# A change to a kernel

A Trainium2 kernel in raw Bass. Each change is traced through the code before it is run; then its result is given, and at the end why.

## The inputs

From the reference program:

~~~python
D_MODEL = 1024
BATCH = 1
SEQ = 512
DEPTH = 1
DEC_BATCH = 8
DEC_SEQ = 4
PAST_LEN = 1024
PAGE_SIZE = 128
GLA_HEADS = 4
GLA_DK = 64
GLA_DV = 128
GLA_GATE_RANK = 16
GLA_TAU = 16.0
GLA_CHUNK = 16
GLA_WIDTH = GLA_HEADS * GLA_DV
NSA_HEADS = 8
NSA_KV_GROUPS = 2
NSA_REP = NSA_HEADS // NSA_KV_GROUPS
NSA_DH = 64
NSA_WIDTH = NSA_HEADS * NSA_DH
KV_WIDTH = NSA_KV_GROUPS * NSA_DH
CMP_STRIDE = 16
CMP_LEN = 2 * CMP_STRIDE
SEL_BLOCK = 64
SEL_PER = SEL_BLOCK // CMP_STRIDE
SEL_TOP_N = 16
WINDOW = 512
Q_BLOCK = 64
D_FF = 2816
CONV_W = 3
RMS_EPS = 1e-6
BIG = 1e30
IN_SIZES = (GLA_HEADS * GLA_DK, GLA_HEADS * GLA_DK, GLA_WIDTH, GLA_GATE_RANK, GLA_WIDTH,
            NSA_WIDTH, KV_WIDTH, KV_WIDTH, KV_WIDTH, KV_WIDTH, KV_WIDTH, KV_WIDTH, 3 * NSA_HEADS)
D_IN = sum(IN_SIZES)
kernel_name = "hymba_gla_nsa_convffn_step"
~~~

The reference program's inputs, by name, type and shape:

~~~text
x_prompt: float32 [1, 512, 1024]
x_sample: float32 [8, 4, 1024]
cache_kv: float32 [1, 80, 128, 4, 2, 64]
cache_win: float32 [1, 8, 512, 2, 2, 64]
state_gla: float32 [1, 8, 4, 64, 128]
state_conv: float32 [1, 8, 2, 2816]
page_table: int32 [8, 8]
c_prompt: float32 [1, 1024]
c_sample: float32 [8, 1024]
norm1: float32 [1, 1024]
norm2: float32 [1, 1024]
w_ada: float32 [1, 1024, 6144]
b_ada: float32 [1, 6144]
w_in: float32 [1, 1024, 2856]
w_gla_a: float32 [1, 16, 256]
b_gla_a: float32 [1, 256]
gla_norm: float32 [1, 512]
q_norm: float32 [1, 64]
kc_norm: float32 [1, 64]
ks_norm: float32 [1, 64]
kw_norm: float32 [1, 64]
w_ck: float32 [1, 32, 64, 64]
w_cv: float32 [1, 32, 64, 64]
nsa_norm: float32 [1, 512]
w_out: float32 [1, 1024, 1024]
w_up: float32 [1, 1024, 2816]
w_gate: float32 [1, 1024, 2816]
conv_w: float32 [1, 3, 2816]
conv_b: float32 [1, 2816]
w_down: float32 [1, 2816, 1024]
~~~

## The kernel

This version passes the check below. Parts that the changes do not touch are left out, as marked.

~~~python
import math
from contextlib import ExitStack
import numpy as np
import concourse.bass as bass
from concourse import mybir
F32 = mybir.dt.float32
I32 = mybir.dt.int32
F32R = mybir.dt.float32r
ALU = mybir.AluOpType
ACT = mybir.ActivationFunctionType
AX = mybir.AxisListType
P = 128
D = 1024
KD = D // P
SEQ = 512
NB = 8
TS = 4
NS = NB * TS
TURNS = 2
SPT = NB // TURNS
PR = SPT * 8 * TS
TOK = SEQ + NS
HALF = TOK // 2
QT = SEQ // P
# ... lines 25 to 28 left out
H = 4
DK = 64
DV = 128
CH = 16
NCH = P // CH
G = 2
R = 4
DH = 64
# ... lines 37 to 46 left out
SEQS = 1 + NB
BAND = 32
# ... lines 49 to 78 left out
def constant_columns():
    at, cols = 0, {}
    for name, width in (("ident", P), ("eps", 1), ("fold", BAND), ("tri", P), ("tri16", P), ("stri", NS), ("stri16", NS),
                        ("seqmask", NB), ("dist", SEQ), ("cbias", QT * G * R * 32), ("cmask", QT * 32),
# ... lines 83 to 89 left out
STATES = EC + NB * 2 * DV
def constants():
# ... lines 92 to 97 left out
    put("ident", np.eye(P))
# ... lines 99 to 108 left out
    b, s = np.arange(NS) // TS, np.arange(NS) % TS
# ... lines 110 to 113 left out
    row, turn_seq = np.arange(PR) % NS, np.arange(PR) // NS
    rs, rt = slope[row // TS][:, None], (row % TS)[:, None]
# ... lines 116 to 118 left out
    seen = (col[None, None] // TS == its) & (col % TS <= rt[:, :, None])
    put("nbias", np.where(seen, rs[:, :, None] * (rt[:, :, None] - col % TS), BIG).reshape(PR, -1))
# ... lines 121 to 123 left out
    g = np.arange(PR) // (R * TS)
    put("group", (g[:, None] == g[None]) & (row[:, None] % TS == row[None] % TS))
    put("seqmask", b[:, None] == np.arange(NB)[None])
# ... lines 127 to 133 left out
        self.eng, self.sem, self.base, self.n, self.i, self.per = eng, sem, 0, 0, None, 0
# ... lines 135 to 138 left out
        at = self.base + self.n
        self.eng.wait_ge(self.sem, at if self.i is None else self.i * self.per + at)
    def link(self, ins):
        self.mark(ins)
        self.settle()
    def enter(self, i, per):
        self.base, self.n, self.i, self.per = self.base + self.n, 0, i, per
# ... lines 146 to 148 left out
def hybrid_layer(nc, A, out, cst):
    scr_gate = nc.dram_tensor("scr_gate", (SPT, G * R, TS, 3, TURNS), F32, kind="Internal").ap()
    with ExitStack() as ctx:
# ... lines 152 to 157 left out
        bank = [twin[n][:, h, :] for n, h in ((0, 0), (0, 1), (1, 0), (1, 1), (2, 0), (3, 0), (3, 1), (2, 1))]
        wide = twin[3]
        span = [b[:, :, :].rearrange("p h n -> p (h n)")[:, 512 - HALF:512 - HALF + TOK] for b in twin]
        shapes = {
# ... lines 162 to 164 left out
            "gr": [P, H, TOK],
# ... lines 166 to 173 left out
        def rounded(ap):
            return bass.AP(tensor=same_place[ap.tensor.name], offset=ap.offset, ap=ap.ap)
# ... lines 176 to 186 left out
        gss = sb("gss", [P, TILES, H + 1])
        table = sb("table", [1, NB * PAGES], I32)
        x = room[:, 14000:14000 + TILES * D].rearrange("p (t d) -> p t d", d=D)
        def at(a, *shape, rows=P):
            n = 1
            for s in shape:
                n *= s
            v = room[0:rows, a:a + n]
            if len(shape) == 2:
                return v.rearrange("p (a b) -> p a b", b=shape[1])
            if len(shape) == 3:
                return v.rearrange("p (a b c) -> p a b c", b=shape[1], c=shape[2])
            return v
        def const(name, rows=P):
            return cs[0:rows, CC[name][0]:CC[name][1]]
# ... lines 202 to 205 left out
        def per_seq(ap):
            return ap.rearrange("p (b t) -> p b t", t=TS) if len(ap.shape) == 2 \
                else ap.rearrange("p k (b t) -> p k b t", t=TS)
        ident, eps = const("ident"), const("eps")
        zf = z[:, :, :].rearrange("p a b -> p (a b)")
        rf = ring[:, :, :].rearrange("p a b -> p (a b)")
        cond, cexp = at(0, P, rows=SEQS * KD), at(1024, P, rows=SEQS * KD)
        frows = qk[0:20, :, :].rearrange("p a b -> p (a b)")[:, 0:DF]
        rows = at(9984, P, rows=74)
        xn, junk = at(4864, TILES, D), at(10112, D)
        kgain = at(13856, 2, DH)
        silu = [at(a, 2, TOK) for a in (10144, 11776)]
        srow = [at(1920 + 512 * n, 512) for n in range(2)]
        garow = at(768, 512)
        arow = [at(n, 512) for n in (1408, 256, 1408, 18608, 12832, 13344)]
        qn = [at(a, G * R * DH) for a in (4096, 4608, 5120, 11808, 12320)]
        sqj = [at(16560 + 512 * n, 512) for n in range(2)]
        gqk = at(3328, 4, TOK)
        gaT = at(5504, TOK, rows=17)
        la, lt = at(6048, TILES, 256), at(7328, TILES, 256)
        bT = at(8608, 2, TOK)
        qe, qg = at(9696, 2, SEQ), at(10720, 2, TOK)
        decay = [at(11808, NCH, P), at(6048, NCH, P)]
        keyc = [at(12832, NCH, P), at(7072, NCH, P)]
        ref = at(8096, 2, QT, NCH)
# ... lines 231 to 237 stand in the diff
        vm = [at(6048, 4, H * DV, rows=NS), at(9696, 4, H * DV, rows=NS)]
        wga = at(11264, 256, rows=17)
        wp = [rf[:, SLOT + 2048 * kv:SLOT + 2048 * (kv + 1)].rearrange("p (j e) -> p j e", j=CST) for kv in range(2)]
        praw = at(12128, 2, G, P)
        hb = at(0, 2 * R, SEQ)
        osq = [hb[:, 2 * r, :] for r in range(R)]
        pt = [[at(4096 + (2 * n + g) * PTW, PTW) for g in range(G)] for n in range(2)]
        cpt = at(10752, G, SEQ)
        kcn, ksq, krs = at(11776, 32), at(11808, 32), at(11840, 32)
        vcr = at(12000, P)
        csc = at(12128, QT, G * R * 32)
        cmn, crs = at(13152, QT * G * R), at(13184, QT * G * R)
        smn, srs, sfac = at(13216, 8), at(13224, 8), at(13232, 8)
        orr = z[:, 3, Z_Q:Z_Q + SEQ]
        ones = at(18432, P)
        sc = [z[:, n, Z_Q:Z_Q + SEQ] for n in range(4)] + [feat[:, n, 0:SEQ] for n in range(4)]
        kpage = [at(14336, 3072), rf[:, 0:3072]]
        kwin = [at(17408, 4, P), at(17920, 4, P), at(18608, 4, P)]
        def key_page(b, n):
# ... lines 257 to 276 left out
        xt, xst = at(8192, QT, D), at(12288, D, rows=NS)
# ... lines 278 to 281 left out
        ys = [at(18352 + n * P, P, rows=NS) for n in range(6)] + [zf[0:NS, 8672 + n * P:8672 + (n + 1) * P] for n in range(2)]
        act = at(0, FT, TOK)
        cv = zf[:, 0:2 * TOK].rearrange("p (a b) -> p a b", a=2)
        cin = zf[:, 1088:1088 + 2 * NB * 6].rearrange("p (a b) -> p a b", a=2)
# ... lines 286 to 306 left out
        def down_tile(s, k):
            c = k // KD
            low, high = down_part(s, c)
            w = slice((k - PARTS[c][0]) * P, (k - PARTS[c][0] + 1) * P)
# ... lines 311 to 327 left out
        ld_s0, vm_ok, sg_out, sg_ok = map(sem, ("ld_s0", "vm_ok", "sg_out", "sg_ok"))
# ... lines 329 to 361 left out
        def pt_home(u):
            r, br, t, g = ATT[u]
            first = pt[br][g][:, t * P:(t + 1) * P]
            return bass.AP(tensor=first.tensor, offset=first.offset, ap=[first.ap[0], [384, t + 1], [1, P]])
# ... lines 366 to 380 left out
        SPLIT = [ROWED[0]] + ROWED[2:]
# ... lines 382 to 424 left out
        def piece_home(p):
# ... lines 426 to 428 left out
            half = slice(w // 3 * 512, (w // 3 + 1) * 512)
            blocks = slice(w // 3 * 32, (w // 3 + 1) * 32)
# ... lines 431 to 449 left out
        def _(sp):
# ... lines 451 to 453 left out
            for name, first, n in (("norm1", 0, 8), ("norm2", 8, 8), ("b_ada", 16, 48), ("gla_norm", 66, 4)):
                sp.dma_start(rows[first:first + n, :],
                             A[name].rearrange("l (k p) -> (l k) p", p=P)).then_inc(ld_rows, 16)
            for name, row in (("kc_norm", 64), ("q_norm", 65)):
                for g in range(G):
                    sp.dma_start(rows[row:row + 1, g * DH:(g + 1) * DH], A[name]).then_inc(ld_rows, 16)
            nsa_rows = A["nsa_norm"].rearrange("l (g r d) -> (l r) g d", g=G, r=R)
            for g in range(G):
                sp.dma_start(rows[70:74, g * DH:(g + 1) * DH], nsa_rows[:, g, :]).then_inc(ld_rows, 16)
# ... lines 463 to 470 left out
            for n, item in enumerate(STREAM):
# ... lines 472 to 491 left out
                if n == 8:
                    sp.dma_start(s0, A["state_gla"].rearrange("l b (p hh) d e -> (l hh d) b p e", p=2)).then_inc(ld_s0, 16)
# ... lines 494 to 515 left out
            def load_keys(b, pages):
# ... lines 517 to 521 left out
                for n, page in enumerate(pages):
# ... lines 523 to 525 left out
                    sp.dma_start(key_page(b, n), cache[bass.ds(page, 1), :, 0:384].rearrange("a p c -> (a p) c")).then_inc(
# ... lines 527 to 535 left out
            for b in range(NB):
                load_keys(b, numbers.pop(b))
                if b < 2 or 3 <= b < NB - 2:
# ... lines 539 to 544 left out
            for n in range(KD):
# ... lines 546 to 555 left out
                col = slice(n * P, (n + 1) * P)
                sp.dma_start(slot[:, 0:H, :], w_out[0:H * DV, col].rearrange(
                    "(k p) n -> p k n", p=P)).then_inc(ld_w[s], 16)
                for g in range(G):
                    sp.dma_start(slot[g * DH:(g + 1) * DH, H:KD, :],
                                 w_out[H * DV + g * R * DH:H * DV + (g + 1) * R * DH, col].rearrange(
# ... lines 562 to 580 left out
            def store_result(n):
                sp.wait_ge(res_ok[n % 2], 2 * (n // 2) + 2)
                col = slice(n * P, (n + 1) * P)
# ... lines 584 to 597 left out
            sp.wait_ge(st_gate, 16 * NB)
# ... lines 599 to 603 left out
        def _(pool):
# ... lines 605 to 608 left out
            pool.dma_start(win_s[0, :, 0:WIN - TS].rearrange("b k a g d -> b (k a g d)"),
                           A["cache_win"][0, :, TS:WIN].rearrange("b k a g d -> b (k a g d)")).then_inc(st, 16)
# ... lines 611 to 619 left out
            for b in range(NB // 2):
                pool.tensor_scalar(vm[0][:, b, :], z[0:NS, QT, 0:H * DV], const("seqmask", NS)[:, b:b + 1], None,
                                   ALU.mult).then_inc(vm_ok, 1)
            pool.wait_ge(sg_out, 2)
            for b in range(NB // 2):
                pool.tensor_scalar(vm[1][:, b, :], z[0:NS, QT, 0:H * DV],
                                   const("seqmask", NS)[:, NB // 2 + b:NB // 2 + b + 1], None,
                                   ALU.mult).then_inc(vm_ok, 1)
            pool.wait_ge(o_ok, 2 * QT)
            pool.dma_start(out[6].rearrange("l b (p hh) d e -> (l b hh d) p e", p=2), S).then_inc(st_gla, 16)
            pool.wait_ge(gla_over, 1)
            pool.dma_start(out[7].rearrange("l b (p hh) d e -> (l hh d) b p e", p=2), s0).then_inc(st_gla, 16)
# ... lines 632 to 640 left out
            for b in range(NB):
                pool.dma_start(scr_gate[b % SPT, :, :, :, b // SPT].rearrange("h t j -> t j h"),
                               gates[b * TS:(b + 1) * TS, QT, :].rearrange("t (j h) -> t j h", j=3)).then_inc(st_gate, 16)
# ... lines 644 to 649 left out
            for b in range(NB):
                pool.dma_start(win_s[0, b, WIN - TS:WIN].rearrange("t a g d -> t (a g d)"),
                               z[b * TS:(b + 1) * TS, QT, Z_KW:Z_NG]).then_inc(st, 16)
            pool.wait_ge(st_gate, 16 * NB)
# ... lines 654 to 656 left out
            for t in range(TILES):
                m = ROWS[t]
                og = z[0:m, t, 0:512].rearrange("p (h d) -> p h d", d=DV)
                pool.tensor_tensor(og, og, spread(gss[0:m, t, 0:H], DV), ALU.mult).then_inc(hb_ok, 1)
# ... lines 661 to 665 left out
            for u in range(TURNS):
                ahead = [value_pages(SPT * u + s) for s in range(3)]
                for s in range(SPT):
# ... lines 669 to 680 left out
                    for n, page in enumerate(pages):
                        pool.dma_start(vpage[s][:, n, :],
                                       cache[bass.ds(page, 1), :, 384:512].rearrange("a p c -> (a p) c")).then_inc(ld_v, 16)
# ... lines 684 to 687 left out
            for n in range(KD):
                pool.wait_ge(w_high_ok, n + 1)
                pool.tensor_tensor(rounded(w_low[n % 2]), w_raw[n % 2], high_part(w_high[n % 2]), ALU.subtract).then_inc(w_split, 1)
                if n >= 3:
                    if n > 3:
                        pool.wait_ge(vm_ok, NB + n - 3)
                    square_sum(n - 2)
            pool.wait_ge(vm_ok, NB + KD - 3)
# ... lines 696 to 702 left out
            for s in range(2):
                pool.wait_ge(y_ok[s], H)
            src, dst = per_seq(hT[:, :, SEQ:TOK]), per_seq(feat[:, :, SEQ:TOK])
            pool.tensor_tensor(dst, src, spread(gain[:, :, 1:SEQS], TS), ALU.mult).then_inc(vm_ok, 1)
            pool.wait_ge(mx_act, TILES + 4 + KD)
            pool.wait_ge(vm_ok, NB + KD - 1)
            pool.tensor_tensor(feat[:, :, SEQ:TOK], feat[:, :, SEQ:TOK], among(hrs[:, SEQ:TOK], KD), ALU.mult).then_inc(vm_ok, 1)
            pool.wait_ge(vm_ok, NB + KD)
            pool.tensor_tensor(dst, dst, spread(mod[:, 3 * KD:4 * KD, 1:SEQS], TS), ALU.add).then_inc(vm_ok, 1)
# ... lines 712 to 719 left out
        def _(pe):
            def flip(dst, src, n=P):
                return pe.transpose(dst, src, ident[0:n, 0:n])
            pe.wait_ge(ld_const, 16)
            pe.wait_ge(ld_rows, 16 * 10)
            flip(bank[0][:, 0:74], rows, 74).then_inc(cols_t, 1)
            pe.wait_ge(cexp_ok, 2)
            flip(bank[1][:, 0:KD * SEQS], cexp, KD * SEQS).then_inc(cT_t, 1)
            def norm_columns(turn, first, last):
                for k in range(first, last):
# ... lines 730 to 733 left out
                    for t in range(QT):
                        ins = flip(norm_bank(k)[:, t * P:(t + 1) * P], xn[:, t, k * P:(k + 1) * P])
                    ins.then_inc(xn_t, 1)
            def norm_transposes(turn):
                pe.wait_ge(xn_ok, TILES * (turn + 1))
                norm_columns(turn, 0, 5)
                for k in range(KD):
                    last = flip(bank[6][:, k * NS:(k + 1) * NS], xn[0:NS, QT, k * P:(k + 1) * P], NS)
                last.then_inc(xn_t, 1)
            def ada_group(m):
# ... lines 744 to 751 left out
                for k in range(KD):
                    band = slice((k % 4) * BAND, (k % 4 + 1) * BAND)
                    last = pe.matmul(ada_bank(m)[band, :], cT[:, k, :], w[:, k, :],
                                     start=(k < 4), stop=(k >= 4), skip_group_check=True)
# ... lines 756 to 762 left out
            def unit_product(u):
# ... lines 764 to 777 left out
                elif kind == "t":
                    i, rows_ = SPLIT.index(n), slice(dst[1] * P, (dst[1] + 1) * P)
                    out_ = b[:, 0:width]
                    def low_weights(stop):
                        pe.wait_ge(u_split, i + 1)
                        for k in range(KD):
                            ins = pe.matmul(out_, rounded(qk[:, k, rows_]), rounded(w_in_raw(n, k)),
                                            start=False, stop=(stop and k == KD - 1))
                        return ins
                    def low_features(stop):
                        for k in range(KD):
                            pe.wait_ge(fl_ok, k + 1)
                            ins = pe.matmul(out_, rounded(feat[:, k, rows_]), rounded(w_in_high(n, k)),
                                            start=False, stop=(stop and k == KD - 1))
                        return ins
                    for k in range(KD):
                        pe.wait_ge(fh_ok, k + 1)
                        pe.wait_ge(u_high_ok, KD // 2 * i + k // 2 + 1)
                        pe.matmul(out_, rounded(qk[:, k, rows_]), rounded(w_in_high(n, k)), start=(k == 0), stop=False)
                    low_features(False)
                    last = low_weights(True)
                elif dst[0] == "gqk":
                    i, cols_ = SPLIT.index(n), slice(c0, c0 + width)
# ... lines 801 to 816 left out
            def sample_rows(r):
# ... lines 818 to 825 left out
                for k in range(KD):
                    band = slice((k % 4) * BAND, (k % 4 + 1) * BAND)
                    last = pe.matmul(bank[ROW_BANK[r]][band, 0:item[2] - c0], feat[:, k, SEQ:TOK], w[:, k, c0:item[2]],
                                     start=(k < 4), stop=(k >= 4), skip_group_check=True)
                last.then_inc(sr_out, 1)
            def gate_rows():
                n = ROWED[1]
                w = stream_slot(n)[:, 0:KD * 528].rearrange("p (k n) -> p k n", k=KD)
                for k in range(KD):
                    band = slice((k % 4) * BAND, (k % 4 + 1) * BAND)
                    last = pe.matmul(bank[4][band, :], w[:, k, 0:BAND], feat[:, k, 0:SEQ],
                                     start=(k < 4), stop=(k >= 4), skip_group_check=True)
# ... lines 838 to 856 left out
            for u in range(EARLY):
# ... lines 858 to 863 left out
                if u == 2:
                    pe.wait_ge(samp_ok, 1)
                    pe.wait_ge(ld_frows, 48)
                    for f in range(FT):
                        last = flip(bank[7][:, f * 20:(f + 1) * 20], frows[:, f * P:(f + 1) * P], 20)
# ... lines 869 to 894 left out
            unit_product(EARLY + 1)
            sample_rows(4)
            ada_group(4)
            pe.wait_ge(lag_ok, 2)
            for p in range(2):
                for t in range(QT):
                    pe.matmul(bank[4 + p][:, t * P:(t + 1) * P], la[:, t, p * P:(p + 1) * P], const("tri16"),
                              start=True, stop=True)
                last = pe.matmul(bank[6][:, p * NS:(p + 1) * NS], la[0:NS, QT, p * P:(p + 1) * P],
                                 const("stri16", NS), start=True, stop=True)
            last.then_inc(b_out, 1)
            unit_product(EARLY + 2)
            unit_product(EARLY + 3)
            ada_flip(4)
            pe.wait_ge(sr_ok, 6)
            ada_group(5)
            pe.wait_ge(glaq_ok, 1)
            for step in range(2 * QT):
                t, p, u = step // 2, step % 2, step % 2
                pe.wait_ge(keyc_ok, step + 1)
# ... lines 915 to 921 stand in the diff
                    ada_flip(5)
                    ada_group(6)
                if step == 6:
                    ada_flip(6)
                    pe.wait_ge(sr_ok, 7)
                    ada_group(7)
                unit_product(EARLY + 4 + step)
                if step == 4:
                    pe.wait_ge(mod_ok, 6)
                    sample_rows(5)
                pe.wait_ge(att_ok, step + 1)
                if step >= 1:
                    pe.wait_ge(o_ok, step)
                for hh in range(2):
                    part, head = slice(hh * DK, (hh + 1) * DK), 2 * p + hh
                    v = z[:, t, head * DV:(head + 1) * DV]
                    dst = bank[6 + hh][:, 0:P]
                    pe.matmul(dst, att[:, u, hh, :], v, start=True, stop=(t == 0))
                    if t:
                        pe.matmul(dst, qg[part, p, t * P:(t + 1) * P], S[part, p, :], start=False, stop=True)
                for hh in range(2):
                    part, head = slice(hh * DK, (hh + 1) * DK), 2 * p + hh
                    last = pe.matmul(bank[6][part, 2 * P:3 * P], kdT[:, u, part],
                                     z[:, t, head * DV:(head + 1) * DV], start=True, stop=True)
                last.then_inc(o_out, 1)
            for h in range(H):
                p, part = h // 2, slice((h % 2) * DK, (h % 2 + 1) * DK)
                pe.matmul(bank[4 + h % 2][0:NS, p * NS:(p + 1) * NS], kes[part, p, :], qg[part, p, SEQ:TOK],
                          start=True, stop=True)
            pe.wait_ge(o_ok, 2 * QT)
            for p in range(2):
                last = flip(bank[6][0:NS, p * P:(p + 1) * P], kds[:, p, :])
            last.then_inc(sg_out, 1)
# ... lines 955 to 978 stand in the diff
                pe.wait_ge(vm_ok, NB // 2 * (half + 1))
                if half:
                    pe.wait_ge(sg_ok, 4)
                for h in range(H):
                    p, part = h // 2, slice((h % 2) * DK, (h % 2 + 1) * DK)
                    last = pe.matmul(bank[4 + 2 * half + p][part, :], kdsT[:, p, part],
                                     vm[half][:, :, h * DV:(h + 1) * DV], start=True, stop=True)
                last.then_inc(sg_out, 1)
            pe.wait_ge(unit_act, 15)
            pe.wait_ge(unit_dve, 14)
            pe.wait_ge(mod_ok, 8)
            for j, (c, b) in enumerate(((Z_KC, 1), (Z_VC, 3))):
                for t in range(QT):
                    last = flip(bank[b][:, t * P:(t + 1) * P], z[:, t, c:c + P])
                last.then_inc(k_t, 1)
            ada_flip(8)
            pe.wait_ge(gla_over, 1)
            pe.wait_ge(qn_ok, TILES)
            for r in range(R):
                for t in range(QT):
                    last = flip(bank[4 + r][:, t * P:(t + 1) * P], qn[t][:, r * P:(r + 1) * P])
                last.then_inc(q_t, 1)
            for r in range(R):
                last = flip(bank[0][:, r * NS:(r + 1) * NS], qn[QT][0:NS, r * P:(r + 1) * P], NS)
            last.then_inc(q_t, 1)
            def compress(dst, kv, keys, first=0, last=CST):
                for j in range(first, last):
                    for g in range(G):
                        part = slice(g * DH, (g + 1) * DH)
                        ins = pe.matmul(dst(g), wp[kv][part, j, :], keys(part, j),
                                        start=(j == 0), stop=(j == CST - 1), skip_group_check=True)
                return ins
            def fold(dst, raw):
                for h in range(2):
                    for g in range(G):
                        ins = pe.matmul(dst(slice(g * DH, (g + 1) * DH)), ident[:, h * DH:(h + 1) * DH], raw(g, h),
                                        start=(h == 0), stop=(h == 1), skip_group_check=True)
# ... lines 1016 to 1018 left out
            def compressed(kv, b):
                for j in range(CST):
                    for g in range(G):
                        part, band_ = slice(g * DH, (g + 1) * DH), slice(j % 4 * BAND, (j % 4 + 1) * BAND)
                        ins = pe.matmul(bank[b + g][band_, 0:P], kT[part, kv, j:j + CST * 31 + 1:CST], wp[kv][part, j, :],
                                        start=(j < 4), stop=(j >= CST - 4), skip_group_check=True)
                ins.then_inc(cmp_pe, 1)
            def selected_columns(c, b):
                for t in range(QT):
                    last = flip(bank[b][:, t * P:(t + 1) * P], z[:, t, c:c + P])
# ... lines 1029 to 1034 left out
            for h in range(2):
                for g in range(G):
                    last = pe.matmul(bank[4][g * DH:(g + 1) * DH, 0:NCP], praw[:, 0, g, h * DH:(h + 1) * DH],
                                     const("fold")[:, h:h + NCP], start=(h == 0), stop=(h == 1), skip_group_check=True)
            last.then_inc(cmp_pe, 1)
            for g in range(G):
                for h in range(2):
                    for r in range(R):
                        last = pe.matmul(bank[7][r * 32:r * 32 + 32 - h, g * DH:(g + 1) * DH],
                                         const("fold")[:, h:32], praw[:, 1, g, h * DH:(h + 1) * DH],
                                         start=(h == 0), stop=(h == 1), skip_group_check=True)
# ... lines 1046 to 1054 left out
            for j, c in enumerate((Z_KS, Z_KW)):
                last = flip(bank[0][:, j * NS:(j + 1) * NS], z[0:NS, QT, c:c + P], NS)
            last.then_inc(k_t, 1)
            pe.wait_ge(cmp_dve, 4)
            for r in range(R):
                for g in range(G):
                    part = slice(g * DH, (g + 1) * DH)
                    last = pe.matmul(bank[4 + g][r * 32:(r + 1) * 32, :], kcn[part, :], qT[part, r, 0:SEQ],
                                     start=True, stop=True, skip_group_check=True)
            last.then_inc(cs_out, 1)
            pe.wait_ge(cpt_ok, 2)
            for g in range(G):
                for t in range(QT):
                    last = flip(bank[4 + g][:, t * P:(t + 1) * P], cpt[:, g, t * P:(t + 1) * P])
            last.then_inc(cs_out, 1)
            def block_turns():
                pe.wait_ge(cp_ok, 1)
                for g in range(G):
                    for t in range(QT):
                        last = flip(bank[6 + g][:, t * P:(t + 1) * P], csc[:, t, g * P:(g + 1) * P])
# ... lines 1075 to 1083 left out
            def weights(n):
                for u in (2 * n, 2 * n + 1):
# ... lines 1086 to 1089 left out
                    for k in range(t + 1):
                        last = flip(bank[4 + u % 2][:, k * P:(k + 1) * P], sc[u % 8][:, k * P:(k + 1) * P])
                    last.then_inc(t_out, 1)
            def block_values(r):
                if r >= 2:
                    pe.wait_ge(osq_ok, r - 1)
                for g in range(G):
                    pe.matmul(bank[6 + r % 2][g * DH:(g + 1) * DH, :], vcr[r * 32:(r + 1) * 32, g * DH:(g + 1) * DH],
                              cpt[r * 32:(r + 1) * 32, g, :], start=True, stop=False, skip_group_check=True)
            def values(r, br):
# ... lines 1100 to 1103 left out
                for k in range(QT):
                    for g in range(G):
                        last = pe.matmul(bank[6 + r % 2][g * DH:(g + 1) * DH, k * P:SEQ],
                                         z[:, k, v0 + g * DH:v0 + (g + 1) * DH],
                                         pt[br][g][:, k * 384 + k * P:k * 384 + SEQ],
                                         start=False, stop=(br == 1 and k == QT - 1), skip_group_check=True)
# ... lines 1110 to 1137 left out
            for k, n in enumerate((2, 3, 5, 6)):
                for t in range(QT):
                    last = flip(bank[n][:, t * P:(t + 1) * P], z[:, t, k * P:(k + 1) * P])
                last.then_inc(mg_t, 1)
            pe.wait_ge(mx_ok, 2)
            for k in range(H):
                last = flip(bank[7][:, k * NS:(k + 1) * NS], z[0:NS, QT, k * P:(k + 1) * P], NS)
            last.then_inc(mg_t, 1)
            def piece(p):
# ... lines 1147 to 1159 left out
                for n in range(4):
                    src = kwin[slot][:, n, :] if w == 6 else key_page(q, h * 4 + n)[:, w % 3 * P:(w % 3 + 1) * P]
                    last = flip(bank[b][:, n * P:(n + 1) * P], src)
                last.then_inc(dt_out, 1)
            def x_flips(k):
                if k in (2, 3):
                    pe.wait_ge(dt_act, TURNED + k - 1)
                if k < KD:
                    for t in range(QT):
                        last = flip(x_turned(k)[:, t * P:(t + 1) * P], xt[:, t, k * P:(k + 1) * P])
                else:
                    for c in range(KD):
                        last = flip(x_turned(k)[:, c * NS:(c + 1) * NS], xst[:, c * P:(c + 1) * P], NS)
                last.then_inc(dt_out, 1)
            def band(s):
                return slice(s * NS, (s + 1) * NS)
            def sample_turn(u, following):
# ... lines 1177 to 1186 left out
                else:
                    pe.wait_ge(mx_ok, H)
# ... lines 1189 to 1196 left out
                blocks = [lambda part, j: dTc[0][part, j], lambda part, j: dTc[1][part, j]]
# ... lines 1198 to 1203 left out
                fold(lambda part: bank[4][part, 0:SPT * NCS].rearrange("p (s n) -> p s n", s=SPT),
# ... lines 1205 to 1210 left out
                if not following:
                    flip(bank[0][:, 0:P], dacc[:, 0:P]).then_inc(mx_t, 1)
# ... lines 1213 to 1221 left out
                fold(lambda part: bank[3][part, 0:SPT * NCS].rearrange("p (s n) -> p s n", s=SPT),
# ... lines 1223 to 1229 left out
                for s in range(SPT):
                    last = flip(bank[2][0:NCS, s * P:(s + 1) * P], dvT[:, s, :])
                last.then_inc(da_pe, 1)
                pe.wait_ge(da_act, u * 4 + 3)
                for k in range(8):
                    flip(wide[:, k // 4, (k % 4) * PR:(k % 4 + 1) * PR], dsel[:, k * P:(k + 1) * P], PR)
                for k, src in enumerate((dsel[:, PAST:PAST + NS], dwin[:, WIN:WIN + NS], pc)):
                    flip(bank[3][0:src.shape[-1], k * PR:(k + 1) * PR], src, PR)
                pe.wait_ge(da_dve, u * 12 + 10)
                for k in range(4):
                    last = flip(bank[2][:, k * PR:(k + 1) * PR], dwin[:, k * P:(k + 1) * P], PR)
# ... lines 1241 to 1247 left out
                for k in range(8):
                    for s in range(SPT):
                        pe.matmul(bank[7][band(s), 0:P], dpt[:, k, band(s)], vpage[s][:, k, :],
                                  start=(k == 0), stop=False, skip_group_check=True)
                for s in range(SPT):
                    pe.matmul(bank[7][band(s), 0:P], dpt[0:NS, 12, band(s)], z[0:NS, QT, Z_VS:Z_VS + P],
                              start=False, stop=True, skip_group_check=True)
                for k in range(4):
                    for s in range(SPT):
                        pe.matmul(bank[7][band(s), P:2 * P], dpt[:, 8 + k, band(s)], vwin[s][:, k, :],
                                  start=(k == 0), stop=False, skip_group_check=True)
                for s in range(SPT):
                    pe.matmul(bank[7][band(s), P:2 * P], dpt[0:NS, 13, band(s)], z[0:NS, QT, Z_VW:Z_VW + P],
                              start=False, stop=True, skip_group_check=True)
                for s in range(SPT):
                    last = pe.matmul(bank[7][band(s), 2 * P:3 * P], dpt[0:NCS, 14, band(s)], dvc[:, s, :],
                                     start=True, stop=True, skip_group_check=True)
# ... lines 1265 to 1271 left out
            flip(bank[2][:, 0:P], dacc[:, P:2 * P]).then_inc(mx_t, 1)
# ... lines 1273 to 1282 left out
            def product(first, n, halfway):
# ... lines 1284 to 1288 left out
                behind(pe, y_ok[s], H * first + n // 2)
                for half in (slice(0, HALF), slice(HALF, TOK)):
                    if half.start:
                        halfway()
                    for k in range(FT if first else KD):
# ... lines 1294 to 1299 left out
                        else:
                            w = slice(k * P, (k + 1) * P)
# ... lines 1302 to 1305 left out
            def result_flips(n):
                s = n % 2
                pe.wait_ge(y_ok[s], H + n // 2 + 1)
                behind(pe, res_ok[s], 2 * (n // 2))
                for t in range(QT):
                    flip(bank[4 + s][:, t * P:(t + 1) * P], hT[:, n, t * P:(t + 1) * P])
                flip(bank[6 + s][0:NS, 0:P], hT[:, n, SEQ:TOK]).then_inc(yt_out, 1)
            def tail_flips(a, b):
                for f in range(a, b):
                    if f == 4 * QT:
                        pe.wait_ge(ut_ok, 2)
                    last = flip(bank[4 + (f // 4) % 4][0:18, (f % 4) * P:(f % 4 + 1) * P], utail[:, f, :])
# ... lines 1318 to 1323 left out
            for src, ready, at_least in ((hacc, vm_ok, NB + KD - 2), (hsq[1], mx_act, TILES + 3 + KD)):
                pe.wait_ge(ready, at_least)
                for half in (slice(0, HALF), slice(HALF, TOK)):
                    last = pe.matmul(span[2][:, half], ones, src[:, half], start=(src is hacc), stop=(src is not hacc),
                                     skip_group_check=True)
# ... lines 1329 to 1332 left out
            halves = [slice(0, HALF), slice(HALF, TOK)]
            def opening_high(k, half):
                for j in range(2):
                    w = slice(k * P, (k + 1) * P)
                    for part, first in ((u_high, k == 0), (u_low, False)):
                        pe.matmul(span[j][:, half], rounded(part[0][j][:, w]), rounded(qk[:, k, half]),
                                  start=first, stop=False, skip_group_check=True)
            def opening_low(k):
                for j in range(2):
                    w = slice(k * P, (k + 1) * P)
                    for half in halves:
                        last = pe.matmul(span[j][:, half], rounded(u_high[0][j][:, w]), rounded(feat[:, k, half]),
                                         start=False, stop=(k == KD - 1), skip_group_check=True)
# ... lines 1346 to 1362 left out
            for n in range(1, FT):
                s = n % 2
                behind(pe, a_ok[s], n // 2)
                for j in range(2):
                    pe.wait_ge(u_split, US + 2 * n + j + 1)
                    for half in halves:
                        for k in range(KD):
                            w = slice(k * P, (k + 1) * P)
# ... lines 1371 to 1385 left out
        def _(act_eng):
# ... lines 1387 to 1452 left out
            for rows_, tiles in ((P, slice(0, QT)), (NS, slice(QT, TILES))):
                v = lt[0:rows_, tiles, :]
                steps.link(a.activation(v, la[0:rows_, tiles, :], ACT.Abs))
# ... lines 1456 to 1461 left out
            for dst, src, sign in ((qe, qe, 1.0), (qg, bT, 1.0), (kes, tail, -1.0), (kds, kds, 1.0),
                                   (ebl, bT[:, :, P - 1:SEQ:P], 1.0), (efac, efac, 1.0),
                                   (ebs, tail[:, :, TS - 1::TS], 1.0)):
# ... lines 1465 to 1467 left out
            def decays(step):
# ... lines 1469 to 1471 left out
                for c in range(NCH):
                    n = (c + 1) * CH
# ... lines 1474 to 1508 left out
            steps.mark(a.activation(gss[:, 0:QT, 0:H], gss[:, 0:QT, 0:H], ACT.Ln, bias=eps, scale=1.0 / DV))
            steps.link(a.activation(sq[:, :, 0:10], sq[:, :, 0:10], ACT.Ln, bias=eps, scale=1.0 / DH))
            a.activation(gss[:, 0:QT, 0:H], gss[:, 0:QT, 0:H], ACT.Exp, scale=-0.5)
# ... lines 1512 to 1518 left out
            a.wait_ge(sg_ok, 4)
# ... lines 1520 to 1527 left out
            steps.mark(a.activation(gss[0:NS, QT, 0:H], gss[0:NS, QT, 0:H], ACT.Ln, bias=eps[0:NS], scale=1.0 / DV))
            steps.mark(a.activation(knew[:, 0:QT, 0:G], knew[:, 0:QT, 0:G], ACT.Ln, bias=eps, scale=1.0 / DH))
            steps.link(a.activation(knew[0:NS, QT, :], knew[0:NS, QT, :], ACT.Ln, bias=eps[0:NS], scale=1.0 / DH))
            a.activation(gss[0:NS, QT, 0:H], gss[0:NS, QT, 0:H], ACT.Exp, scale=-0.5).then_inc(mx_act, TILES + 1)
# ... lines 1532 to 1627 left out
            def squared(n):
                a.wait_ge(y_ok[n % 2], n // 2 + 1)
                if n >= 2:
                    a.wait_ge(vm_ok, NB + max(n - 2, 1))
# ... lines 1632 to 1655 left out
            for k in range(KD):
                if k == 2:
                    a.wait_ge(vm_ok, NB + KD + 1)
# ... lines 1659 to 1661 left out
            def convolution(n):
# ... lines 1663 to 1668 left out
                steps.mark(a.activation(inp[:, :, 2:6], per_seq(up[:, SEQ:TOK]), ACT.Copy))
# ... lines 1670 to 1701 left out
        def _(v):
# ... lines 1703 to 1724 left out
            def norm(turn):
# ... lines 1726 to 1735 left out
                src = bank[6][:, 0:KD * NS].rearrange("p (k b t) -> p k b t", k=KD, t=TS)
                dst = per_seq(feat[:, :, SEQ:TOK])
                v.tensor_tensor(dst, src, spread(gain[:, :, 1:SEQS], TS), ALU.mult).then_inc(feat_ok, 1)
                v.wait_ge(feat_ok, 6 * turn + 5)
                v.tensor_tensor(dst, dst, spread(mod[:, first:first + KD, 1:SEQS], TS), ALU.add).then_inc(feat_ok, 1)
# ... lines 1741 to 1759 left out
            for n in range(1, EARLY, 2):
# ... lines 1761 to 1767 left out
                if n == 3:
# ... lines 1769 to 1781 left out
                    steps.settle()
                    for p in range(2):
                        steps.mark(v.reciprocal(silu[p], silu[p]))
                    steps.settle()
                    for h in range(H):
                        v.scalar_tensor_tensor(out=gr[:, h, :], in0=gr[:, h, :], scalar=cols[:, 66 + h:67 + h],
                                               in1=silu[h // 2][:, h % 2, :], op0=ALU.mult, op1=ALU.mult)
            v.wait_ge(la_out, 1)
            for j in range(2):
                last = v.tensor_copy(la[:, 2 * j:2 * j + 2, :], bank[4 + j][:, :].rearrange("p (t n) -> p t n", t=2))
            last.then_inc(la_ok, 1)
            v.tensor_copy(la[0:NS, QT, :], bank[6][0:NS, 0:256]).then_inc(la_ok, 1)
            v.wait_ge(la_ok, 2)
            for j, (m, tiles) in enumerate(((P, slice(0, QT)), (NS, slice(QT, TILES)))):
                v.wait_ge(lal_ok, j + 1)
                v.scalar_tensor_tensor(out=la[0:m, tiles, :], in0=la[0:m, tiles, :], scalar=0.0, in1=lt[0:m, tiles, :],
                                       op0=ALU.min, op1=ALU.subtract).then_inc(lag_ok, 1)
            unit_out_of_bank(EARLY + 1)
            ada_row_out(4)
            v.wait_ge(b_out, 1)
# ... lines 1802 to 1807 stand in the diff
                                     bT[:, p, 0:SEQ].rearrange("p (t c s) -> p t c s", c=NCH, s=CH)[:, :, 0:NCH - 1, CH - 1])
            link(last)
            for p in range(2):
                v.tensor_tensor(qe[:, p, :].rearrange("p (c s) -> p c s", s=CH),
                                bT[:, p, 0:SEQ].rearrange("p (c s) -> p c s", s=CH),
                                spread(ref[:, p].rearrange("p t c -> p (t c)"), CH), ALU.subtract)
                tail = per_seq(bT[:, p, SEQ:TOK])
                v.tensor_tensor(per_seq(kds[:, p, :]), spread(tail[:, :, TS - 1], TS), tail, ALU.subtract)
            v.tensor_tensor(efac, bT[:, :, P - 1:SEQ:P], ref[:, :, :, NCH - 1], ALU.subtract).then_inc(dl_ok, 1)
            v.memset(decay[0], 0.0)
            v.memset(decay[1], 0.0)
            v.wait_ge(ex_ok, 1)
            for p in range(2):
                v.scalar_tensor_tensor(out=qe[:, p, :], in0=gqk[:, p, 0:SEQ], scalar=DK ** -0.5, in1=qe[:, p, :],
                                       op0=ALU.mult, op1=ALU.mult)
            v.scalar_tensor_tensor(out=qg, in0=gqk[:, 0:2, :], scalar=DK ** -0.5, in1=qg, op0=ALU.mult, op1=ALU.mult)
            v.tensor_tensor(kes, kes, gqk[:, 2:4, SEQ:TOK], ALU.mult)
            v.tensor_tensor(kds, kds, gqk[:, 2:4, SEQ:TOK], ALU.mult).then_inc(glaq_ok, 1)
            def chunk_keys(step):
                t, p, u = step // 2, step % 2, step % 2
                v.wait_ge(dec_ok, step + 1)
                v.tensor_tensor(keyc[u], decay[u], among(gqk[:, 2 + p, t * P:(t + 1) * P], NCH),
# ... lines 1830 to 1835 left out
            for step in range(2 * QT):
                t, p, u = step // 2, step % 2, step % 2
                v.wait_ge(att_out, step + 1)
                for hh in range(2):
                    v.tensor_tensor(att[:, u, hh, :], bank[4 + hh][:, 0:P], const("tri"), ALU.mult)
                v.tensor_copy(kdT[:, u, :], bank[4][:, 2 * P:3 * P]).then_inc(att_ok, 1)
                if step + 1 < 2 * QT:
                    chunk_keys(step + 1)
                v.wait_ge(o_out, step + 1)
                for hh in range(2):
                    h = 2 * p + hh
                    v.tensor_copy(z[:, t, h * DV:(h + 1) * DV], bank[6 + hh][:, 0:P])
                U = bank[6][:, 2 * P:3 * P]
                if t == 0:
                    v.tensor_scalar(S[:, p, :], U, efac[:, p, t:t + 1], None, ALU.mult).then_inc(o_ok, 1)
                else:
                    link(v.tensor_scalar(utmp, U, efac[:, p, t:t + 1], None, ALU.mult))
                    v.scalar_tensor_tensor(out=S[:, p, :], in0=S[:, p, :], scalar=ebl[:, p, t:t + 1], in1=utmp,
                                           op0=ALU.mult, op1=ALU.add).then_inc(o_ok, 1)
                if step in (1, 6):
                    mod_group(5 if step == 1 else 6)
# ... lines 1857 to 1862 stand in the diff
                                       among(const("stri", NS), 2), ALU.mult)
            last.then_inc(sg_ok, 1)
            v.tensor_copy(kdsT, bank[6][0:NS, 0:2 * P].rearrange("p (h n) -> p h n", h=2)).then_inc(sg_ok, 1)
            def square_sums(job, out_, rows_, *shape):
                v.wait_ge(qsq_ok, job + 1)
                n = math.prod(shape)
                names = "p (a b d) -> p a b d" if len(shape) == 3 else "p (a d) -> p a d"
                sizes = dict(a=shape[0], d=shape[-1])
                src = sqj[job % 2][0:rows_, 0:n].rearrange(names, **sizes)
                v.tensor_reduce(out_, src, AX.X, ALU.add).then_inc(qss_ok, 1)
            for t in range(TILES):
                square_sums(t, sq[0:ROWS[t], t, 0:8], ROWS[t], G * R, DH)
            for t in range(QT):
# ... lines 1876 to 1884 stand in the diff
            v.wait_ge(qrs_ok, 1)
            for t in range(TILES):
                m = ROWS[t]
                src = z[0:m, t, Z_Q:Z_KC].rearrange("p (g r d) -> p g r d", g=G, r=R)
                dst = qn[t][0:m].rearrange("p (r g d) -> p g r d", g=G, r=R)
                rs = sq[0:m, t, 0:8].rearrange("p (g r) -> p g r", g=G)
                v.tensor_tensor(dst, src, spread(rs, DH), ALU.mult).then_inc(qn_ok, 1)
            unit_out_of_bank(EARLY + 13)
            mod_group(7)
            ada_row_out(8)
            v.wait_ge(sg_out, 3)
            v.wait_ge(vm_ok, NB)
            v.tensor_copy(z[0:NS, QT, 0:H * DV], bank[6][0:NS, :]).then_inc(sg_ok, 1)
            for half in range(2):
                v.wait_ge(sg_out, 4 + half)
                for p in range(2):
                    part = s0[:, 4 * half:4 * half + 4, p, :]
                    last = v.tensor_tensor(part, part, bank[4 + 2 * half + p][:, :].rearrange("p (b e) -> p b e", b=4), ALU.add)
            last.then_inc(gla_over, 1)
            v.memset(nss[:, 0:1], 0.0).then_inc(hb_free, 1)
# ... lines 1905 to 1907 left out
            square_sums(LATE_JOBS + 2, gss[0:NS, QT, 0:H], NS, H, DV)
# ... lines 1909 to 2000 left out
            def out_columns(r):
                v.wait_ge(pv_out, 2 * r + 2)
                v.tensor_scalar(feat[:, H + r, 0:SEQ], bank[6 + r % 2][:, :], cols[:, 70 + r:71 + r], None,
# ... lines 2004 to 2021 left out
            for r in range(R):
                v.tensor_tensor(feat[:, H + r, 0:SEQ], feat[:, H + r, 0:SEQ], orr, ALU.mult).then_inc(mx_ok, 1)
            v.wait_ge(mg_t, 5)
            v.tensor_tensor(feat[:, 0:H, SEQ:TOK], bank[7][:, 0:H * NS].rearrange("p (k n) -> p k n", k=H),
# ... lines 2026 to 2029 left out
            def queries(u):
                for g in range(G):
                    part = slice(g * DH, (g + 1) * DH)
                    first = SEQ + u * SPT * TS
                    last = v.tensor_copy(qbd[part, :, g, :].rearrange("p s (r t) -> p s r t", r=R),
                                         qT[part, :, first:first + SPT * TS].rearrange("p r (s t) -> p s r t", s=SPT))
# ... lines 2036 to 2039 left out
            def raw_output(u):
                for g in range(G):
                    part, first = slice(g * DH, (g + 1) * DH), SEQ + u * SPT * TS
                    src = bank[2 * u][part, 0:P].rearrange("p (s g r t) -> p s g r t", s=SPT, g=G, r=R)[:, :, g, :, :]
                    last = v.tensor_copy(feat[part, H:KD, first:first + SPT * TS].rearrange("p r (s t) -> p s r t", s=SPT), src)
                return last
            def sample_turn(u, following):
# ... lines 2047 to 2066 left out
                own = const("nbias", PR)[:, u * NS:(u + 1) * NS]
                v.tensor_tensor(dsel[:, PAST:PAST + NS], bank[4][0:PR, 64:96], own, ALU.add)
                link(v.tensor_tensor(dwin[:, WIN:WIN + NS], bank[4][0:PR, 96:128], own, ALU.add))
# ... lines 2070 to 2129 left out
            v.tensor_tensor(sqs, feat[:, H:KD, SEQ:TOK], feat[:, H:KD, SEQ:TOK], ALU.mult).then_inc(mxq_ok, 1)
            link(v.tensor_tensor(feat[:, H:KD, SEQ:TOK], feat[:, H:KD, SEQ:TOK], spread(cols[:, 66 + H:66 + KD], NS), ALU.mult))
            v.wait_ge(mx_act, TILES + 3)
            v.tensor_tensor(feat[:, H:KD, SEQ:TOK], feat[:, H:KD, SEQ:TOK], among(ors, R), ALU.mult).then_inc(mx_ok, 2)
            def residual(first, n):
                s = n % 2
                v.wait_ge(y_out, KD * first + n + 1)
                behind(v, y_ok[1 - s], H * first + (n + 1) // 2)
                m = mod[:, (2 + 3 * first) * KD + n, :]
                steps.mark(v.tensor_tensor(per_seq(stmp[first]), per_seq(span[s][:, SEQ:TOK]), spread(m[:, 1:SEQS], TS), ALU.mult))
# ... lines 2140 to 2165 left out
            for n in range(FT):
# ... lines 2167 to 2170 left out
                c, cs_ = cv[:, s, 0:SEQ], per_seq(cv[:, s, SEQ:TOK])
# ... lines 2172 to 2201 left out
_OUTS = [(1, SEQ, D), (NB, TS, D), (1, 1, SEQ, 4, G, DH), (1, NB, TS, 4, G, DH), (1, 1, WIN, 2, G, DH),
         (1, NB, WIN, 2, G, DH), (1, 1, H, DK, DV), (1, NB, H, DK, DV), (1, 1, 2, DF), (1, NB, 2, DF)]
# ... lines 2204 to 2218 left out
~~~

## The check

Each version is built for the chip and then run in the instruction-level simulator with its race detector on. The run must end, and the outputs must be finite and agree with the reference within bounds. A version can fail by a data race, a semaphore race, a deadlock, NaN or inf, wrong values, a read of memory that it has not written, or a refusal by the build. The simulator fills memory that was never written with NaN and refuses most reads of bytes that still belong to an earlier tile.

## Change 1, to the kernel above

~~~diff
--- before.py
+++ after.py
@@ -231,7 +231,8 @@
         kes, kds = at(8160, 2, NS), at(8224, 2, NS)
         ebl, efac, ebs = at(8288, 2, QT), at(8296, 2, QT), at(8304, 2, NB)
         knew = at(18576, TILES, 4)
-        oTs, attS = at(8320, H, NS), at(8448, H, NS, rows=NS)
+        ob, attS = at(8320, DV), at(8448, H, NS, rows=NS)
+        own = at(12832, 2, NB, NS)
         S = at(0, 2, DV)
         att, kdT, kdsT, utmp = at(256, 2, 2, P), at(768, 2, P), at(1024, 2, P, rows=NS), at(1280, DV)
         s0 = cs[:, EC:EC + NB * 2 * DV].rearrange("p (b q e) -> p b q e", b=NB, q=2)
@@ -915,7 +916,8 @@
                 for c in range(NCH):
                     for hh in range(2):
                         part = slice(hh * DK, (hh + 1) * DK)
-                        pe.matmul(bank[4 + hh][:, c * CH:(c + 1) * CH], keyc[u][part, c, :],
+                        seen = (c + 1) * CH
+                        pe.matmul(bank[4 + hh][0:seen, c * CH:(c + 1) * CH], keyc[u][part, c, 0:seen],
                                   qe[part, p, t * P + c * CH:t * P + (c + 1) * CH], start=True, stop=True)
                 flip(bank[4][:, 2 * P:3 * P], keyc[u][:, NCH - 1, :]).then_inc(att_out, 1)
                 if step == 1:
@@ -955,24 +957,22 @@
             unit_product(EARLY + 12)
             pe.wait_ge(sg_ok, 2)
             pe.wait_ge(ld_s0, 16)
-            for p in range(2):
-                for hh in range(2):
-                    h = 2 * p + hh
-                    pe.matmul(bank[4 + hh][:, p * NS:(p + 1) * NS], z[0:NS, QT, h * DV:(h + 1) * DV], attS[:, h, :],
-                              start=True, stop=False, skip_group_check=True)
-                for b in range(NB):
-                    for hh in range(2):
-                        part = slice(hh * DK, (hh + 1) * DK)
-                        last = pe.matmul(bank[4 + hh][:, p * NS + b * TS:p * NS + (b + 1) * TS], s0[part, b, p, :],
-                                         qg[part, p, SEQ + b * TS:SEQ + (b + 1) * TS],
-                                         start=False, stop=(b == NB - 1), skip_group_check=True)
+            for h in range(H):
+                pe.matmul(bank[4][h * NS:(h + 1) * NS, 0:DV], attS[:, h, :], z[0:NS, QT, h * DV:(h + 1) * DV],
+                          start=True, stop=False, skip_group_check=True)
+            for b in range(NB):
+                for h in range(H):
+                    part = slice(h % 2 * DK, (h % 2 + 1) * DK)
+                    last = pe.matmul(bank[4][h * NS:(h + 1) * NS, 0:DV], own[part, h // 2, b, :], s0[part, b, h // 2, :],
+                                     start=False, stop=(b == NB - 1), skip_group_check=True)
             last.then_inc(sg_out, 1)
             unit_product(EARLY + 13)
             ada_flip(7)
             ada_group(8)
             pe.wait_ge(sg_ok, 3)
             for h in range(H):
-                last = flip(bank[6][0:NS, h * P:(h + 1) * P], oTs[:, h, :])
+                rows_ = slice(h * NS, (h + 1) * NS)
+                last = pe.matmul(bank[6][0:NS, h * DV:(h + 1) * DV], ident[rows_, rows_], ob[rows_, :], start=True, stop=True)
             last.then_inc(sg_out, 1)
             unit_product(EARLY + 14)
             for half in range(2):
@@ -1802,6 +1802,8 @@
             for p in range(2):
                 v.tensor_copy(bT[:, p, 0:SEQ], bank[4 + p][:, :])
             link(v.tensor_copy(bT[:, :, SEQ:TOK], bank[6][:, 0:2 * NS].rearrange("p (j n) -> p j n", j=2)))
+            for p in range(2):
+                v.memset(bank[4 + p][:, 0:P], 0.0)
             link(v.memset(ref, 0.0))
             for p in range(2):
                 last = v.tensor_copy(ref[:, p, :, 1:NCH],
@@ -1857,6 +1859,10 @@
                     ada_row_out(6 if step == 1 else 7)
                 if step % 2:
                     unit_out_of_bank(EARLY + 4 + step)
+            link(v.memset(own[:, :, :, :], 0.0))
+            first = own[:, :, 0, 0:TS]
+            v.tensor_copy(bass.AP(tensor=first.tensor, offset=first.offset, ap=[first.ap[0], [NB * NS, 2], [NS + TS, NB], [1, TS]]),
+                          per_seq(qg[:, :, SEQ:TOK]))
             v.wait_ge(sg_out, 1)
             for hh in range(2):
                 last = v.tensor_tensor(attS[:, hh::2, :], bank[4 + hh][0:NS, 0:2 * NS].rearrange("p (h n) -> p h n", h=2),
@@ -1876,9 +1882,7 @@
                 square_sums(TILES + t, gss[:, t, 0:H], P, H, DV)
             square_sums(TILES + QT, sq[:, 0:QT, 8:10], P, QT, G, DH)
             v.wait_ge(sg_out, 2)
-            for hh in range(2):
-                last = v.tensor_copy(oTs[:, hh::2, :], bank[4 + hh][:, 0:2 * NS].rearrange("p (h n) -> p h n", h=2))
-            last.then_inc(sg_ok, 1)
+            v.tensor_copy(ob, bank[4][:, 0:DV]).then_inc(sg_ok, 1)
             v.wait_ge(ld_s0, 16)
             for p in range(2):
                 link(v.tensor_tensor(s0[:, :, p, :], s0[:, :, p, :], spread(ebs[:, p, :], DV), ALU.mult))
~~~

### Trace

1. Hunks in order.
   - Buffers: `oTs` becomes `ob = at(8320, DV)`, and `own = at(12832, 2, NB, NS)` is new.
   - PE steps: the score matmul is cut to M = `seen` in banks 4 and 5.
   - PE samples: the output moves to bank 4, as rows (h, n) by 128 columns, with `own` as stationary operand. Four 32-row identity matmuls into bank 6 replace the flips of `oTs`.
   - DVE: banks 4 and 5, columns 0:128, are zeroed after the `b_out` copies.
   - DVE: after the step loop `own` is zeroed and filled from `qg`.
   - DVE: one copy into `ob` replaces two copies. It still gives one `sg_ok`.

2. Triangular scores. For c=0, M is 16; for c=3 it is 64; for c=7 it is 128. The multiply of `bank[4 + hh][:, 0:P]` by `const("tri")` reads all 128 rows. Are the skipped rows ever written? `v.memset(bank[4 + p][:, 0:P], 0.0)` gives them zeros. The Trainium skill says that `first_mm` clears bits and not data, so rows from `seen` on keep what was there. The skipped entries are keys later than the query chunk, and `const("tri")` masks finite contents. An fp32 write to PSUM by the vector engine is legal.

3. Order of that memset. `link(v.tensor_copy(bT[:, :, SEQ:TOK], ...))` precedes it, so the earlier bank reads have finished. The first score matmul waits `keyc_ok` 1, which comes from `chunk_keys`, later on the same vector queue and beyond `link(v.memset(ref, 0.0))`. Banks 4 and 5 were already being read there by the copies. The bank choice of the overlapping `unit_product` and `ada_group(5)` is left out.

4. Contents of `own`. Its strides are 256 for p, 36 for b and 1 for t. Element (p, b, t) lands at 256p + 32b + 4b + t, which is `own[:, p, b, 4b+t]`. For b=7 the last element is 256 + 252 + 3 = 511, inside 512. The zeroing is linked ahead of the copy. `per_seq(qg[:, :, SEQ:TOK])` has shape (2, 8, 4) and matches. `qg` ends at 11808 and the pool overwrites it through `vm[1]` only after `sg_out` 2, so the source is intact.

5. Sample products. `attS[:, h, :]` is [32, 32] and z is [32, 128], so the output is [32, 128] in quadrant h of bank 4. `start=True` with M=32 clears only quadrant h, so the four groups keep separate bits. For each b, `own[part, h // 2, b, :]` is [64, 32] and `s0[part, b, h // 2, :]` is [64, 128]. Only columns 4b..4b+3 of the stationary operand are nonzero, so other samples receive zero. The algebra holds.

6. `ob` takes 8320..8447 and `attS` starts at 8448, so they do not meet. `ident[rows_, rows_]` is a 32×32 identity starting at partitions 0, 32, 64 and 96, aligned with `ob[rows_, :]`. The result [32, 128] at columns 128h of bank 6 matches the old flips.

7. These four matmuls use different row tiles and write one bank × quadrant with no wait between them. The Trainium skill warns that on silicon such writes can raise a collision. Would the check report it? The removed block put an `attS` matmul (K=32 at partition 0) and an `s0` matmul (K=64 at partition 64) into bank 5, also with no wait between them, and that version passed. The silicon concern stays, but it is weak evidence for a failure of the simulated check.

8. Space for `own`: 2·8·32 = 512 words, 12832..13343. `keyc[0] = at(12832, NCH, P)` covers 12832..13855. Its last reader is step 6; step 7 uses `keyc[1]`. The vector engine waits `att_out` 8 before leaving the loop, so `keyc[0]` is dead.

9. A second name covers the same words: `arow = [at(n, 512) for n in (1408, 256, 1408, 18608, 12832, 13344)]`. Entry 4 is exactly 12832..13343. The indexing line is left out, so the printed schedule must identify its group.
   - Entry 1 (256..767) overlaps `att` (256..767). Groups 5, 6 and 7 are live while the steps write `att`: `ada_flip(5)` is at step 1, group 6 leaves its bank at step 1, group 7 at step 6. None of them can use it.
   - Entry 4 overlaps `keyc[0]`, live through step 6. Group 6, written at step 1 and flipped at step 6, cannot use it.
   - An index m−2 would put group 6 in entry 4; m−4 would put group 5 in entry 1; m−5 would put group 6 there. An index m mod 6 would put group 7 there.
   - The offset m−3 fits everything: 4→256, 5→1408, 6→18608, 7→12832, 8→13344. If that is the index, six entries serve groups 3 to 8, and group 7 enters 12832 at step 6, just when `keyc[0]` dies.

10. Lifetime of group 7's row. The vector engine runs `ada_row_out(6 if step == 1 else 7)` at step 6, then step 7, then `link(v.memset(own[:, :, :, :], 0.0))` and the copy. On PE, `ada_flip(7)` stands after the sample products, `last.then_inc(sg_out, 1)` and `unit_product(EARLY + 13)`. Could that flip come before the memset? PE passes `pe.wait_ge(sg_ok, 2)` first, and both increments follow the `own` writes on the vector queue. So the flip always reads `own` in place of the modulation row.

11. Effect. The flip transposes zeros and finite `qg` values, and `mod_group(7)` takes the result as modulation columns. The modulation columns feed the gains, shifts and residual scales of the layer, so the outputs move by far more than rounding.

12. Class of that fault. The row write and the `own` memset are both on the vector queue, with step 7's exchange with PE between them (`att_ok`, then `o_out` 8). The flip follows `sg_ok` 2. The accesses are ordered, so a data race is not the expected report. The bytes are written and finite, so neither NaN nor an unwritten read follows. No semaphore count that another engine waits for changed, and the added `link` waits only for its own queue's steps, so a hang has no source.

13. Weighing. The score, sample and identity changes hold up on the printed lines. The row-tile sharing is only possible trouble. The overlap of `own` with the modulation row of group 7 hits on every schedule, given the indexing deduced in step 9, which is the one unseen link. The expected result is a run that ends with finite but wrong outputs.

Verdict before the run: it gives wrong values (chance of passing: 10 in 100).

### Result

The version failed with a data race.

~~~text
PsumBankConflict: PSUM bank conflict (core 0): PE WRITE(bank56) and the earlier PE WRITE(bank56) both use PSUM bank 7, partitions 0-31, and nothing orders them: the earlier instruction is PE instruction #994 and engine PE is only synchronized with PE instructions through #957. PSUM collision: two Tensor Engine matmuls from different row tiles (stationary operands at SBUF partitions 0 and 32, tiling mode 32x32) write the same PSUM bank quadrant (partitions 0-31 and 0-31) without ordering. The PE array runs different row tiles of one tiling mode concurrently; on trn2 this is NRT error 1004 (PSUM_COLLISION) at 4 or more fp32 columns per matmul and silently wrong sums at 1-2 columns.
Prior Instruction I-4258 :  PE Matmult wait:S[sg_ok]>=3 out=[dt.float32@bank56_set+512:[[1024, 32], [1, 128]]] in=[dt.float32@room_set+8320:[[19120, 32], [1, 128]], dt.float32@cs_set:[[4097, 32], [1, 32]]] start_tensor_calc=True stop_tensor_calc=True tile_size=(32, 32) tile_position=(0, 0) 
Current Instruction I-4259 :  PE Matmult out=[dt.float32@bank56_set+640:[[1024, 32], [1, 128]]] in=[dt.float32@room_set+620160:[[19120, 32], [1, 128]], dt.float32@cs_set+131136:[[4097, 32], [1, 32]]] start_tensor_calc=True stop_tensor_calc=True tile_size=(32, 32) tile_position=(32, 0) 
~~~

## Trying a fix

Step 7 found it: I-4258 and I-4259 are the h=0 and h=1 identity matmuls, tile_position (0, 0) and (32, 0), writing quadrant 0-31 of `bank[6]`. One K=128 row tile must serve all h. Steps 9 to 11's likely overlap of `own` with group 7's row is mended too.

~~~diff
--- before.py
+++ after.py
@@ -233,5 +233,5 @@
         knew = at(18576, TILES, 4)
         ob, attS = at(8320, DV), at(8448, H, NS, rows=NS)
-        own = at(12832, 2, NB, NS)
+        own = at(13344, 2, NB, NS)
         S = at(0, 2, DV)
         att, kdT, kdsT, utmp = at(256, 2, 2, P), at(768, 2, P), at(1024, 2, P, rows=NS), at(1280, DV)
@@ -973,5 +973,5 @@
             for h in range(H):
                 rows_ = slice(h * NS, (h + 1) * NS)
-                last = pe.matmul(bank[6][0:NS, h * DV:(h + 1) * DV], ident[rows_, rows_], ob[rows_, :], start=True, stop=True)
+                last = pe.matmul(bank[6][0:NS, h * DV:(h + 1) * DV], ident[:, rows_], ob, start=True, stop=True)
             last.then_inc(sg_out, 1)
             unit_product(EARLY + 14)
~~~

Columns `rows_` of the full identity select the same 32 rows of `ob`, whose 128 rows are all written, so the values stay and every matmul spans all rows. `own` now fills 13344..13855, the dead tail of `keyc[0]`, below `kgain`. If the index is the m−3 of step 9, group 8's row shares it, but `ada_row_out(8)` follows the wait for `sg_out` 2. The risk is a left-out user of those words, or numerical bounds not reached before. Chance of passing: 86 in 100.

The patched version passed the check.

The run confirms that the collision is gone; the patched version was not run on a chip. The patch cures the fault and keeps the change, giving up only the overlap of four row tiles. "One K=128 row tile must serve all h" is too strong: waits between the four, or four banks, would also do. Moving `own` guesses at the left-out `arow` indexing, and no run tested it alone.

## Why change 1 failed

The rule is in the message and in the Trainium skill's page "PSUM — Partial Sum Buffer": writes from different row tiles of one tiling mode into one bank × quadrant must be ordered. Queue order and disjoint columns do not supply that order. Before the change, the flips of `oTs[:, h, :]` spanned 128 partitions, so all four used one row tile. A chip would have the fault too: error 1004 starts at 4 columns, and each write has 128.

The trace in hindsight. Step 7 found the exact pair and dropped it: "that version passed. The silicon concern stays, but it is weak evidence". It assumed that the removed block was the same case. There, the `attS` matmul spans 32 rows of the array and the `s0` matmul 64, each with 128 stationary columns, so their tiling modes differ, and the two `s0` halves went to different banks. Step 6 called the slices "aligned" and tested only the algebra.

Step 13's "only possible trouble" was therefore wrong, and so was its claim that the identity change holds up on the printed lines: those lines show the conflict.

Steps 9 to 11 deduced an `arow` index by elimination and built a certain overwrite on it. The indexing is left out, the failing run reported no wrong values, and the patched version moved `own` together with the real cure. Its pass is therefore no evidence that the overlap was a fault. Step 13 named the indexing as the one unseen link, but "always reads `own`" in step 10 states the overwrite without that condition, and the verdict of wrong values rested on it.

To carry over. When a matmul's operands are cut to partition slices that start at different multiples of 32, check whether outputs with no wait between them share a PSUM bank and quadrant; in one tiling mode, disjoint columns and queue order do not make that safe. An earlier neighbour that passes is a precedent only if its row tiles and tiling mode match and its outputs too share a PSUM bank and quadrant with no wait between them.
